# A change to a kernel

A Trainium2 kernel in Tile. Each change is traced through the code before it is run; then its result is given, and at the end why.

## The inputs

From the reference program:

~~~python
D_MODEL = 1024
BATCH = 1
SEQ = 512
DEPTH = 1
GRID_W = 64
CTX_LEN = 256
EPS = 1e-6
N_MOD = 6
SGU_WIDTH = 1024
SGU_CHUNK = 128
SGU_GROUPS = 8
SGU_GROUP_DIM = SGU_WIDTH // SGU_GROUPS
GLA_HEADS = 4
GLA_KEY_DIM = D_MODEL // 2
GLA_VAL_DIM = D_MODEL
GLA_HEAD_K = GLA_KEY_DIM // GLA_HEADS
GLA_HEAD_V = GLA_VAL_DIM // GLA_HEADS
GLA_RANK = 16
GLA_GATE_NORMALIZER = 16.0
GLA_CHUNK = 64
D_FF = 2816
CONV_K = 3
IN_SPLITS = (SGU_WIDTH, SGU_WIDTH, GLA_KEY_DIM, GLA_VAL_DIM, D_MODEL, D_MODEL, GLA_KEY_DIM, GLA_VAL_DIM, 2 * GLA_RANK)
D_IN = sum(IN_SPLITS)
OFF_KVG = sum(IN_SPLITS[:6])
kernel_name = "hybrid_sgu_gla_convglu_prefix_dit"
_drawn_inputs = setup_inputs
def setup_inputs(seed: int = 0) -> dict:
    key = jax.random.key(seed)
    ks = jax.random.split(key, 32)
    def nrm(k, shape, scale):
        return jax.random.normal(k, shape, jnp.float32) * scale
    def gain(k, shape):
        return 1.0 + nrm(k, shape, 0.1)
    D = D_MODEL
    return {
        "x": nrm(ks[0], (BATCH, SEQ, D), 1.0),
        "c": nrm(ks[1], (BATCH, D), 1.0),
        "ctx": nrm(ks[2], (BATCH, CTX_LEN, D), 1.0),
        "c_ctx": nrm(ks[3], (D,), 1.0),
        "w_ada": nrm(ks[4], (DEPTH, D, N_MOD * D), 0.5 * D ** -0.5),
        "b_ada": nrm(ks[5], (DEPTH, N_MOD * D), 0.01),
        "norm1_g": gain(ks[6], (DEPTH, D)),
        "norm2_g": gain(ks[7], (DEPTH, D)),
        "w_in": nrm(ks[8], (DEPTH, D, D_IN), D ** -0.5),
        "sgu_ln_g": gain(ks[9], (DEPTH, SGU_WIDTH)),
        "sgu_ln_b": nrm(ks[10], (DEPTH, SGU_WIDTH), 0.01),
        "sgu_w": nrm(ks[11], (DEPTH, SGU_GROUPS, SGU_CHUNK, SGU_CHUNK), 0.5 * SGU_CHUNK ** -0.5),
        "sgu_b": gain(ks[12], (DEPTH, SGU_GROUPS, SGU_CHUNK)),
        "gla_w2": nrm(ks[13], (DEPTH, 2, GLA_RANK, GLA_KEY_DIM), GLA_RANK ** -0.5),
        "gla_b2": nrm(ks[14], (DEPTH, 2, GLA_KEY_DIM), 0.1),
        "gla_norm_g": gain(ks[15], (DEPTH, GLA_VAL_DIM)),
        "w_br_a": nrm(ks[16], (DEPTH, SGU_WIDTH, D), SGU_WIDTH ** -0.5),
        "w_br_b": nrm(ks[17], (DEPTH, GLA_VAL_DIM, D), GLA_VAL_DIM ** -0.5),
        "w_o": nrm(ks[18], (DEPTH, D, D), D ** -0.5),
        "ffn_w_up": nrm(ks[19], (DEPTH, D, 2 * D_FF), D ** -0.5),
        "ffn_conv_w": nrm(ks[20], (DEPTH, CONV_K, CONV_K, D_FF), 1.0 / CONV_K),
        "ffn_conv_b": nrm(ks[21], (DEPTH, D_FF), 0.01),
        "ffn_w_down": nrm(ks[22], (DEPTH, D_FF, D), D_FF ** -0.5),
        "final_norm_g": gain(ks[23], (D,)),
    }
def setup_inputs(seed=0):
    import zlib
    import numpy as np
    out = dict(_drawn_inputs(seed))
    spreads = {}
    factors = {'ctx': 4.032,
     'c_ctx': 6.136,
     'b_ada': 5.034,
     'sgu_ln_g': 8.0,
     'sgu_ln_b': 64.0,
     'sgu_b': 4.652,
     'gla_w2': 2.708,
     'gla_b2': 8.0,
     'gla_norm_g': 5.028,
     'ffn_conv_b': 31.983}
    for name, (base, spread) in spreads.items():
        noise = np.random.default_rng([zlib.crc32(name.encode()), seed]).standard_normal(out[name].shape)
        drawn = base * np.exp(spread * noise) if base else spread * noise
        out[name] = __import__('jax').numpy.asarray(drawn.astype(out[name].dtype))
    for name, factor in factors.items():
        out[name] = (out[name] * factor).astype(out[name].dtype)
    return out
~~~

## The kernel

This version passes the check below. Parts that the changes do not touch are left out, as marked.

~~~python
from contextlib import ExitStack
import concourse.bass as bass
import concourse.tile as tile
from concourse import mybir
from concourse.masks import make_identity
from concourse._compat import with_exitstack
F32 = mybir.dt.float32
F32R = mybir.dt.float32r
BF16 = mybir.dt.bfloat16
U32 = mybir.dt.uint32
AF = mybir.ActivationFunctionType
ALU = mybir.AluOpType
AX = mybir.AxisListType
P = 128
D = 1024
S = 512
LC = 256
KT = 8
NH = 4
FF = 2816
FT = 22
GW = 64
EPS = 1e-6
O_U, O_VS, O_Q, O_R, O_GA, O_GB, O_K, O_V, O_LR = 0, 1024, 2048, 2560, 3584, 4608, 5632, 6144, 7168
HEAP = 44
LATE = 27
AHEAD = 3
@with_exitstack
def backbone_kernel(
    stack: ExitStack,
    tc: tile.TileContext,
    x, c, ctx, c_ctx, w_ada, b_ada, norm1_g, norm2_g, w_in, sgu_ln_g, sgu_ln_b, sgu_w, sgu_b,
    gla_w2, gla_b2, gla_norm_g, w_br_a, w_br_b, w_o, ffn_w_up, ffn_conv_w, ffn_conv_b,
    ffn_w_down, final_norm_g, out,
):
    nc = tc.nc
    V, A, G, T = nc.vector, nc.scalar, nc.gpsimd, nc.tensor
    cp = stack.enter_context(tc.tile_pool(name="cp", bufs=1))
    wp = stack.enter_context(tc.tile_pool(name="wp", bufs=5))
    hp = stack.enter_context(tc.tile_pool(name="hp", bufs=HEAP))
    lp = stack.enter_context(tc.tile_pool(name="lp", bufs=LATE))
    sp = stack.enter_context(tc.tile_pool(name="sp", bufs=8))
    pm = stack.enter_context(tc.tile_pool(name="pm", bufs=4, space=bass.MemoryType.PSUM))
    pg = stack.enter_context(tc.tile_pool(name="pg", bufs=4, space=bass.MemoryType.PSUM))
    cnt = [0]
    def nm(s):
        cnt[0] += 1
        return f"{s}_{cnt[0]}"
    def heap(shape, dt=F32, s="h"):
        return hp.tile(shape, dt, tag="h", name=nm(s))
    def late(shape, dt=F32, s="l"):
        return lp.tile(shape, dt, tag="l", name=nm(s))
    def small(n, s="s"):
        return sp.tile([P, n], F32, tag=f"sm{n}", name=nm(s))
    def mm():
        return pm.tile([P, 512], F32, tag="mm", name=nm("mm"))
    def gl():
        return pg.tile([P, 512], F32, tag="gl", name=nm("gl"))
    def const(shape, s, dt=F32):
        return cp.tile(shape, dt, tag=s, name=s)
    dma = nc.sync.dma_start
    def traced():
        return nc.cur_bb.bb.instructions
    def in_order(start, *engines):
        last = {}
        for i in traced()[start:]:
            e = i.engine
            if e in engines:
                if e in last:
                    tc.add_manual_dep(i, last[e], mybir.DependencyInfo(
                        mybir.DependencyClass.NoSync, mybir.DependencyReason.DATA), reason="in_order")
                last[e] = i.name
    def behind(start, name):
        for i in traced()[start:]:
            tc.add_manual_dep(i, name, mybir.DependencyInfo(
                mybir.DependencyClass.NoSync, mybir.DependencyReason.DATA), reason="behind")
    def table_for(func):
        name = [i.name for i in traced() if i.engine == nc.scalar.engine][-1]
        start = len(traced())
        A.preload_act_table(func)
        behind(start, name)
    ident = const([P, P], "ident")
    make_identity(nc, ident)
    ones = const([P, P], "ones")
    G.memset(ones, 1.0)
    maskf = const([P, P], "maskf")
    G.affine_select(out=maskf, in_=ones, pattern=[[1, P]], base=0, channel_multiplier=-1,
                    compare_op=ALU.is_ge, fill=0.0)
    maskb = const([P, P], "maskb")
    G.affine_select(out=maskb, in_=ones, pattern=[[-1, P]], base=0, channel_multiplier=1,
                    compare_op=ALU.is_ge, fill=0.0)
    eps_t = const([P, 1], "eps_t")
    G.memset(eps_t, EPS)
    one_t = const([P, 1], "one_t")
    G.memset(one_t, 1.0)
    masks = (maskf.bitcast(U32), maskb.bitcast(U32))
    r8 = lambda ap: ap.rearrange("(a p) -> a p", p=P)
    adma = nc.scalar.dma_start
    A.preload_act_table_set("natural_log_exp_and_others")
    rows_a = late([72, P], s="rows")
    for o, ap in ((0, c[0]), (8, c_ctx), (16, norm1_g[0]), (24, b_ada[0])):
        adma(rows_a[o:o + ap.shape[0] // P, :], r8(ap))
    def tok_load(ap, n, pool):
        tiles = []
        for t in range(n):
            pair = [pool([P, 512], s="xin") for _ in range(2)]
            for hf in range(2):
                dma(pair[hf], ap[t * P:(t + 1) * P, hf * 512:(hf + 1) * 512])
            tiles.append(pair)
        return tiles
    START = len(traced())
    xin = tok_load(x[0], 4, heap)
    specs, loads, last_load = [], [], {}
    def raw_tile(kn, n):
        return wp.tile([P, kn, n], F32, tag="raw", name=nm("raw"), bufs=4)
    def split_new(raw, kn, n):
        wh = wp.tile([P, kn, n], F32R, tag="wh", name=nm("wh"))
        wl = wp.tile([P, kn, n], F32R, tag="wl", name=nm("wl"))
        A.copy(wh, raw)
        V.tensor_tensor(wl, raw, wh.bitcast(F32), op=ALU.subtract)
        return wh, wl
    def w_cols(w, c0, n=P, k0=0, kn=KT, scaled=False):
        ap = w[k0 * P:(k0 + kn) * P, c0:c0 + n].rearrange("(k p) c -> p k c", p=P)
        held = []
        def load():
            held.append(raw_tile(kn, n))
            dma(held[0], ap)
            last_load["cols"] = traced()[-1].name
        def split():
            if not scaled:
                return split_new(held.pop(), kn, n)
            raw = held.pop()
            wh = wp.tile([P, kn, n], F32R, tag="wh", name=nm("wh"))
            wl = wp.tile([P, kn, n], F32R, tag="wl", name=nm("wl"))
            for kk in range(kn):
                g_ = gng[:, k0 + kk:k0 + kk + 1]
                A.mul(wh[:, kk, :], raw[:, kk, :], g_)
                V.scalar_tensor_tensor(wl[:, kk, :], raw[:, kk, :], g_, wh[:, kk, :].bitcast(F32), op0=ALU.mult,
                                       op1=ALU.subtract)
            return wh, wl
        loads.append((len(specs), load))
        specs.append(split)
    def w_wide(w, scaled=False):
        for hf in range(2):
            for k in range(KT // 2):
                w_cols(w, hf * 512, 512, 2 * k, 2, scaled)
    def w_strassen(w, c0, add_b12=False, low_first=False):
        base = len(specs)
        blk = lambda kh, nh, j: w[(4 * kh + 2 * j) * P:(4 * kh + 2 * j + 2) * P, c0 + nh * 512:c0 + nh * 512 + 512]
        raws = {}
        tt = [None, None]
        def load_raw(name, kh, nh, j):
            def load():
                raws[name, j] = raw_tile(2, 512)
                dma(raws[name, j], blk(kh, nh, j).rearrange("(k p) c -> p k c", p=P))
                last_load[name] = traced()[-1].name
            return load
        def add_rows(j, kh, nh):
            for kk in range(2):
                G.dma_start(tt[j][kk], blk(kh, nh, j)[kk * P:(kk + 1) * P, :], accum_op=ALU.add)
        def load_b12(j):
            def load():
                load_raw("b12", 0, 1, j)()
                if add_b12:
                    G.dma_start(raws["b12", j], blk(0, 0, j).rearrange("(k p) c -> p k c", p=P), accum_op=ALU.add)
            return load
        def load_t(j):
            def load():
                tt[j] = [(late if low_first else heap)([P, 512], s="tt") for _ in range(2)]
                start = len(traced())
                for kk in range(2):
                    dma(tt[j][kk], blk(1, 1, j)[kk * P:(kk + 1) * P, :])
                if low_first:
                    behind(start, last_load["cols"])
                add_rows(j, 0, 1)
            return load
        def split_t(j):
            wh = wp.tile([P, 2, 512], F32R, tag="wh", name=nm("wh"))
            wl = wp.tile([P, 2, 512], F32R, tag="wl", name=nm("wl"))
            for kk in range(2):
                A.copy(wh[:, kk, :], tt[j][kk])
                V.tensor_tensor(wl[:, kk, :], tt[j][kk], wh[:, kk, :].bitcast(F32), op=ALU.subtract)
            return wh, wl
        def split_raw(name, j):
            return lambda: split_new(raws.pop((name, j)), 2, 512)
        def split_t2(j):
            def split():
                r11, r12 = raws["b11k", j], raws["b12", j]
                for kk in range(2):
                    V.tensor_tensor(tt[j][kk], tt[j][kk], r11[:, kk, :], op=ALU.add)
                w = split_t(j)
                raws.pop(("b11k", j))
                if not add_b12:
                    V.tensor_tensor(r12, r12, r11, op=ALU.add)
                add_rows(j, 1, 0)
                return w
            return split
        def split_b11(j):
            def split():
                raws["b11k", j] = raws["b11", j]
                return split_new(raws.pop(("b11", j)), 2, 512)
            return split
        js = range(2)
        b21, t1 = [split_raw("b21", j) for j in js], [split_raw("b12", j) for j in js]
        t4 = [lambda j=j: split_t(j) for j in js]
        specs.extend([split_b11(j) for j in js] + [(lambda j=j: split_t(j)) for j in js] + [split_t2(j) for j in js] +
                     (t1 + t4 + b21 if low_first else b21 + t1 + t4) + [split_raw("b22", j) for j in js])
        for o, fs in ((0, [load_raw("b11", 0, 0, j) for j in js]), (2, [load_t(j) for j in js]),
                      (4, [load_b12(j) for j in js]),
                      (10 if low_first else 6, [load_raw("b21", 1, 0, j) for j in js]),
                      (12 if low_first else 10, [load_raw("b22", 1, 1, j) for j in js])):
            loads.extend((base + o + j, fs[j]) for j in js)
    wi = w_in[0]
    for h in range(1, NH):
        if h > 1:
            w_cols(wi, O_V + h * 256, 256, 0, 4)
            w_cols(wi, O_V + h * 256, 256, 4, 4)
        for hh in ((1, 2), (3,), ())[h - 1]:
            w_cols(wi, O_K + hh * P)
            w_cols(wi, O_Q + hh * P)
    for hf in range(2):
        for k in range(KT // 2):
            w_cols(wi, O_VS + hf * 512, 512, 2 * k, 2)
    for j in range(KT):
        w_cols(wi, O_U + j * P)
    w_wide(w_br_a[0])
    w_strassen(wi, O_GA)
    w_strassen(wi, O_GB)
    w_strassen(wi, O_R)
    w_wide(w_br_b[0], scaled=True)
    w_strassen(w_o[0], 0, True, True)
    for f in range(FT):
        w_cols(ffn_w_up[0], f * P)
        w_cols(ffn_w_up[0], FF + f * P)
    splits = {}
    pos = [0, 0, 0]
    def stream_load(upto):
        while pos[0] < len(loads) and loads[pos[0]][0] < upto:
            loads[pos[0]][1]()
            pos[0] += 1
    def stream_split(upto):
        while pos[1] < min(upto, len(specs)):
            i = pos[1]
            stream_load(i + 1)
            splits[i] = specs[i]()
            pos[1] += 1
    def weights(lead=1, ahead=AHEAD):
        i = pos[2]
        pos[2] += 1
        stream_split(i + 1 + lead)
        stream_load(i + 1 + ahead)
        return splits.pop(i)
    GROUPS = (1, 1, 1, 1, 2, 2)
    NG = len(GROUPS)
    G0 = [sum(GROUPS[:i]) for i in range(NG)]
    fv = [tuple(wp.tile([P, 2, 512], dt, tag=tag, name=nm(tag), **kw)
                for tag, dt, kw in (("raw", F32, dict(bufs=4)), ("wh", F32R, {}), ("wl", F32R, {})))
          for _ in range(4)]
    fqk = []
    w_lr = late([P, KT, 32], s="w_lr")
    adma(w_lr, wi[:, O_LR:O_LR + 32].rearrange("(k p) c -> p k c", p=P))
    def ada_load(g):
        wa = []
        cg = GROUPS[g] * P
        nk = 512 // cg
        for kp in range(KT // nk):
            for kind in range(2):
                t_ = (heap if g in (3, 4) else late)([P, nk, cg], s="wa")
                c0 = kind * D + G0[g] * P
                dma(t_, w_ada[0, kp * nk * P:(kp + 1) * nk * P, c0:c0 + cg].rearrange("(k p) c -> p k c", p=P))
                wa.append(t_)
        return wa
    def first_load(i):
        rows = lambda c0, n: wi[2 * i * P:(2 * i + 2) * P, c0:c0 + n].rearrange("(k p) c -> p k c", p=P)
        dma(fv[i][0], rows(O_V, 512))
        raw = heap([P, 2, 2, P], s="qkraw")
        for j, c0 in enumerate((O_Q, O_K)):
            dma(raw[:, j], rows(c0, P))
        fqk.append((raw, late([P, 2, 2, P], F32R, s="qkh"), late([P, 2, 2, P], F32R, s="qkl")))
    was = {0: ada_load(0)}
    first_load(0)
    was[1] = ada_load(1)
    was[2] = ada_load(2)
    first_load(1)
    was[3] = ada_load(3)
    was[4] = ada_load(4)
    first_load(2)
    was[5] = ada_load(5)
    first_load(3)
    cin = tok_load(ctx[0], 2, late)
    in_order(START, nc.sync.engine)
    rows_b = late([40, P], s="rows")
    for o, ap in ((0, norm2_g[0]), (8, sgu_ln_g[0]), (16, sgu_ln_b[0]), (24, gla_norm_g[0])):
        G.dma_start(rows_b[o:o + 8, :], r8(ap))
    G.dma_start(rows_b[32:40, :], gla_b2[0].rearrange("d (h p) -> (d h) p", p=P))
    w2r = []
    for d in range(2):
        raw = late([96, 512], s="w2r")
        G.memset(raw, 0.0)
        for m in range(3):
            G.dma_start(raw[32 * m + 16 * d:32 * m + 16 * d + 16, :], gla_w2[0, d])
        w2r.append(raw)
    bg = []
    def tick(n=1):
        for _ in range(n):
            while bg:
                try:
                    next(bg[0])
                    break
                except StopIteration:
                    bg.pop(0)
    def drain():
        while bg:
            tick()
    def split_act(src, n=512, s="a", lo_pool=heap, hi_pool=heap, eng=None):
        hi = hi_pool([P, n], F32R, s=s + "h")
        lo = lo_pool([P, n], F32R, s=s + "l")
        (eng or V.tensor_copy)(hi, src)
        V.tensor_tensor(lo, src, hi.bitcast(F32), op=ALU.subtract)
        return hi, lo
    def prod_k(ps, w, acts, k, c0, n):
        wh, wl = w
        ah, al = acts[k]
        for i, (a, b) in enumerate(((wh, ah), (wh, al), (wl, ah))):
            T.matmul(ps, a[:, k, :], b[:, c0:c0 + n], start=(k == 0 and i == 0), stop=(k == KT - 1 and i == 2))
    def prod_cm(ps, w, acts, c0=0, n=512):
        for k in range(KT):
            prod_k(ps, w, acts, k, c0, n)
    def prods_cm(pss, ws, acts, c0, n, then=None):
        for k in range(KT):
            ah, al = acts[k]
            steps = [(u, z) for u in range(len(ws)) for z in range(3)]
            if k == 0:
                steps.sort(key=lambda uz: uz[1])
            for u, z in steps:
                wh, wl = ws[u]
                a, b = ((wh, ah), (wl, ah), (wh, al))[z]
                T.matmul(pss[u], a[:, k, :], b[:, c0:c0 + n], start=(k == 0 and z == 0), stop=(k == KT - 1 and z == 2))
            if then:
                then(k)
    def prod_tm(ps, w2, acts, t):
        for k in range(KT):
            wh, wl = w2[k // 4]
            ah, al = acts[k]
            for i, (a, b) in enumerate(((ah, wh), (ah, wl), (al, wh))):
                T.matmul(ps, a[:, t * P:(t + 1) * P], b[:, k % 4, :], start=(k == 0 and i == 0),
                         stop=(k == KT - 1 and i == 2))
    def wide_step(ps, w, acts, t, k):
        wh, wl = w
        ah, al = acts(k, t)
        for i, (a, b) in enumerate(((ah, wh), (ah, wl), (al, wh))):
            T.matmul(ps, a, b[:, k % 2, :], start=(k == 0 and i == 0), stop=(k == KT - 1 and i == 2))
    def of_cols(acts):
        return lambda k, t: [z[:, t * P:(t + 1) * P] for z in acts[k]]
    def of_blocks(acts):
        return lambda k, t: [z[:, (k % 4) * P:(k % 4 + 1) * P] for z in acts[t, k // 4]]
    def wide_half(hf, pss, acts, done, step, lead=4, ahead=AHEAD):
        for k2 in range(KT // 2):
            w = weights(1, ahead)
            for kk in range(2):
                for t in range(4):
                    wide_step(pss[t], w, acts, t, 2 * k2 + kk)
                step()
            if k2:
                stream_split(pos[2] + min(k2 + 1, lead))
        for t in range(4):
            done(hf, t, pss[t])
    def wide_tm(acts, done, step, order=(0, 1, 2, 3)):
        wide_half(0, [mm() for _ in range(4)], acts, done, step)
        ws = [weights() for _ in range(KT // 2)]
        for t in order:
            ps = (mm if t != order[0] else gl)()
            for k in range(KT):
                wide_step(ps, ws[k // 2], acts, t, k)
            done(1, t, ps)
            step()
            step()
    def wide_kk(acts, done, step):
        wide_half(0, [mm() for _ in range(4)], acts, done, step, 2)
        wide_half(1, [gl() for _ in range(4)], acts, done, step, 2, 6)
    def strassen(acts, done, step, low_first=False):
        def prod(ps, name, again):
            for j in range(2):
                wh, wl = weights(3, 6)
                for t in range(2):
                    for kk in range(2):
                        ah, al = acts(name, 2 * j + kk, t)
                        first = j == 0 and kk == 0 and not again
                        for i, (a, b) in enumerate(((ah, wh), (ah, wl), (al, wh))):
                            T.matmul(ps[t], a, b[:, kk, :], start=(first and i == 0),
                                     stop=(j == 1 and kk == 1 and i == 2), skip_group_check=again)
                step()
        pair = lambda pool: [pool() for _ in range(2)]
        a = pair(mm)
# ... lines 395 to 408 left out
        def c11():
            prod(a, "a12", True)
            for t in range(2):
                done(0, t, a[t], 1.0)
        if not low_first:
            c11()
        prod(c, "s1", True)
# ... lines 416 to 426 left out
    def rstd_of(ss, n, dim):
        r = small(n, "rstd")
        A.activation(r, ss, AF.Sqrt, bias=eps_t, scale=1.0 / dim)
        V.reciprocal(r, r)
        return r
    def columns(rows, n, name, bank=mm):
        ps = bank()
        T.transpose(ps[:, :n], rows, ident[:n, :n])
        cols_ = const([P, n], name)
        V.tensor_copy(cols_, ps[:, :n])
        return cols_
# ... lines 438 to 441 left out
    V.tensor_scalar(sg, sg, 1.0, None, op0=ALU.add)
# ... lines 443 to 458 left out
    def norm_sq(pair, hf, ss):
        junk = heap([P, 512], BF16, s="junk")
        A.activation(junk, pair[hf], AF.Square, accum_out=ss[:, hf:hf + 1])
    def rstd_a(ss):
        s1, v, r = small(1, "ss1"), small(1, "v"), small(1, "r")
        V.tensor_tensor(s1, ss[:, 0:1], ss[:, 1:2], op=ALU.add)
        V.tensor_scalar(v, s1, 1.0 / D, EPS, op0=ALU.mult, op1=ALU.add)
        A.activation(r, v, AF.Ln)
        A.activation(r, r, AF.Exp, scale=-0.5)
        return v, r
    def rstd_b(v, r):
        t_ = small(1, "t")
        V.tensor_tensor(t_, r, r, op=ALU.mult)
        V.scalar_tensor_tensor(t_, t_, -0.5, v, op0=ALU.mult, op1=ALU.mult)
        V.scalar_tensor_tensor(r, t_, 1.5, r, op0=ALU.add, op1=ALU.mult)
    def norm_scale(pair, r, split=False):
        V.tensor_scalar(pair[0], pair[0], r, None, op0=ALU.mult)
        if split:
            A.mul(pair[1], pair[1], r)
        else:
            V.tensor_scalar(pair[1], pair[1], r, None, op0=ALU.mult)
    def norm_tiles(tiles, then):
        n = len(tiles)
        ss = [small(2, "ss") for _ in range(n)]
        todo = [(t, hf) for t in range(n) for hf in range(2)]
        sq = lambda: norm_sq(tiles[todo[0][0]], todo[0][1], ss[todo.pop(0)[0]]) if todo else None
        vr = [None] * n
        sq()
# ... lines 487 to 496 left out
    STRICT = len(traced())
    xps = [(mm, gl)[k < 1 or k > 4]() for k in range(KT - 1)]
    def x_turn(ps, t, k):
        T.transpose(ps[:, t * P:(t + 1) * P], xin[t][k // 4][:, (k % 4) * P:(k % 4 + 1) * P], ident)
    fx = [heap([P, S], s="xT") for _ in range(KT)]
    def x_out(k, ps, eng):
        eng(fx[k], ps)
    def x_turns(t):
        if t == 3:
            dot0.extend(ada_dot(0))
            V.tensor_copy(*dot0)
            ada_sel(0, dot0[0])
        for k in range(KT - 1):
            x_turn(xps[k], t, k)
# ... lines 511 to 513 left out
    def first_high(i):
        for raw, wh, _ in (fqk[i], fv[i]):
            A.copy(wh, raw)
    def first_low(i):
        for raw, wh, wl in (fqk[i], fv[i]):
            V.tensor_tensor(wl, raw, wh.bitcast(F32), op=ALU.subtract)
    hx, hc, fc = [], [], []
    def ada_dot(g):
        cg = GROUPS[g] * P
        wa = was.pop(g)
        nk = 512 // cg
        aps = gl()
        for k in range(KT):
            for kind in range(2):
                j = kind + 2 * (k % 2)
                T.matmul(aps[32 * j:32 * j + 32, :cg], cs[:, k, :], wa[2 * (k // nk) + kind][:, k % nk, :],
                         start=(k < 2), stop=(k >= KT - 2), tile_position=(0, 32 * j))
        return [heap([P, cg], s="asb"), aps[:, :cg]]
    def ada_sel(g, asb):
        ng = GROUPS[g]
        k0 = G0[g]
        sel = gl()
        for b in range(ng):
            T.matmul(sel[:, b * 4:b * 4 + 4], asb[:, b * P:(b + 1) * P], selm, start=True, stop=True)
        sv = sel[:, :4 * ng].rearrange("p (b k r) -> p b k r", b=ng, k=2)
        ks = slice(k0, k0 + ng)
        V.tensor_tensor(am[:, ks, :], sv[:, :, 1, :], bsc1[:, ks].unsqueeze(2).to_broadcast([P, ng, 2]), op=ALU.add)
        V.tensor_tensor(am[:, ks, :], am[:, ks, :], n1g[:, ks].unsqueeze(2).to_broadcast([P, ng, 2]), op=ALU.mult)
        V.tensor_tensor(bm_[:, ks, :], sv[:, :, 0, :], bada[:, ks].unsqueeze(2).to_broadcast([P, ng, 2]), op=ALU.add)
    def ada_mod(g):
        k0 = G0[g]
        for k in range(k0, k0 + GROUPS[g]):
            f = fx[k]
            if k == 0:
                A.activation(f, xps[0], AF.Identity, bias=bm_[:, 0, 0:1], scale=am[:, 0, 0:1])
            else:
                V.tensor_scalar(f, f, am[:, k, 0:1], bm_[:, k, 0:1], op0=ALU.mult, op1=ALU.add)
            hx.append(split_act(f, S, "hx", eng=V.tensor_copy if k == k0 else A.copy))
            if k in (4, 6):
                first_high(k // 2)
                first_low(k // 2)
    def ctx_turn(k2):
        ps = gl()
        for kk in range(2):
            k = 2 * k2 + kk
            for t in range(2):
                o = kk * 256 + t * P
                T.transpose(ps[:, o:o + P], cin[t][k // 4][:, (k % 4) * P:(k % 4 + 1) * P], ident)
        return ps
    def ctx_mod(k2, ps):
        f = heap([P, 2, LC], s="hcf")
        hi = heap([P, 2, LC], F32R, s="hch")
        lo = heap([P, 2, LC], F32R, s="hcl")
        for kk in range(2):
            k = 2 * k2 + kk
            A.activation(f[:, kk, :], ps[:, kk * 256:(kk + 1) * 256], AF.Identity, bias=bm_[:, k, 1:2],
                         scale=am[:, k, 1:2])
            fc.append(f[:, kk, :])
            hc.append((hi[:, kk, :], lo[:, kk, :]))
        V.tensor_copy(hi, f)
        V.tensor_tensor(lo, f, hi.bitcast(F32), op=ALU.subtract)
    def lr_stack(dst, ps):
        V.tensor_copy(dst, ps)
        V.tensor_tensor(dst[64:96, :], ps[64:96, :], dst[64:96, :].bitcast(F32), op=ALU.subtract)
    def lr_part(ps, f, k0):
        for k in range(k0, k0 + 4):
            j = 32 * (k % 4)
            T.matmul(ps[j:j + 32, :], w_lr[:, k, :], f[k], start=(k < 4), stop=(k >= 4), tile_position=(0, j))
    def lr_out(dst, sb, n):
        ps = gl()
        T.matmul(ps[:96, :n], sel96.rearrange("p a b -> p (a b)"), sb, start=True, stop=True)
        lr_stack(dst, ps[:96, :n])
    QS = float(P) ** -0.5
    kxs, qxs = {}, {}
    def first_step(i, k, z):
        ah, al = hx[k]
        _, wh, wl = (fqk if i < 2 else fv)[k // 2]
        w, a = ((wh, ah), (wh, al), (wl, ah))[z]
        if i < 2:
            a, b = w[:, i, k % 2, :], a
        else:
            a, b = a[:, (i - 2) * P:(i - 1) * P], w[:, k % 2, :]
        T.matmul(fps[i], a, b, start=(k == 0 and z == 0), stop=(k == KT - 1 and z == 2))
    def first_out(i):
        if i < 2:
            t_ = heap([P, S], s="kq")
            (qxs, kxs)[i][0] = t_
            if i == 0:
                A.mul(t_, fps[0], QS)
            else:
                V.tensor_copy(t_, fps[1])
        else:
            v_out(i - 2, fps[i])
    def v_out(t, ps):
        dst = [[z[:, t % 2, :] for z in (heads[h]["vx"][t // 2] if t < 4 else heads[h]["vc"])] for h in range(2)]
        for h in range(2):
            A.copy(dst[h][0], ps[:, h * 256:(h + 1) * 256])
        for h in range(2):
            V.tensor_tensor(dst[h][1], ps[:, h * 256:(h + 1) * 256], dst[h][0].bitcast(F32), op=ALU.subtract)
    def split_ps(hi, lo, ps):
        A.copy(hi, ps)
        V.tensor_tensor(lo, ps, hi.bitcast(F32), op=ALU.subtract)
    heads = [dict() for _ in range(NH)]
    o_tok = []
    def v_tiles(h):
        heads[h]["vx"] = [[late([P, 2, 256], F32R, s="vx") for _ in range(2)] for _ in range(2)]
        heads[h]["vc"] = [late([P, 2, 256], F32R, s="vc") for _ in range(2)]
    w2s = []
    def w2_stack():
        for raw in w2r:
            st = late([96, 512], F32R, s="w2s")
            V.tensor_copy(st, raw)
            V.tensor_tensor(st[32:64, :], raw[32:64, :], st[32:64, :].bitcast(F32), op=ALU.subtract)
            w2s.append(st)
# ... lines 628 to 644 left out
    AT = {0: 1, 1: 0, 2: 1, 3: 1, 4: 0}
    for k in range(KT):
# ... lines 647 to 682 left out
        if k % 4 == 3:
            lr_part(lrp, fx, k - 3)
    k1 = splits.pop(0)
    pos[2] = 1
    kps = gl()
# ... lines 688 to 706 left out
    def gate_col(h):
        return ([b2[:, d * 4 + h:d * 4 + h + 1] for d in range(2)],
                [w2s[d][:, h * P:(h + 1) * P] for d in range(2)])
    def step_zc(h):
        zc_head(h)
        zc_tail(h)
    def zc_head(h):
        S_ = heads[h]
# ... lines 715 to 725 left out
    def zc_tail(h):
        S_ = heads[h]
        l, m = S_.pop("zc")
        A.activation(l, l, AF.Exp, scale=-1.0)
        A.activation(l, l, AF.Ln, bias=one_t)
        for d in range(2):
            r = slice(None, None, -1 if d == 0 else 1)
            V.tensor_tensor_scan(m[:, d, r], m[:, d, r], l[:, d, r], 0.0, op0=ALU.add, op1=ALU.subtract)
            G.memset(l[:, d, LC - 1:LC] if d == 0 else l[:, d, 0:1], 1.0)
            A.activation(l[:, d, d:LC - 1 + d], m[:, d, 1 - d:LC - d], AF.Exp, scale=1.0 / 16)
        S_["ec"] = l
    def step_zx(h):
        zx_head(h)
        zx_tail(h)
    def zx_head(h):
        S_ = heads[h]
# ... lines 742 to 756 left out
    def zx_tail(h):
        S_ = heads[h]
        lx, mx = S_.pop("zx")
        for t_ in lx:
            A.activation(t_, t_, AF.Exp, scale=-1.0)
# ... lines 762 to 786 left out
    def step_decay(h):
        S_ = heads[h]
        kx, qx, kc = kxs.pop(h), qxs.pop(h), kcs.pop(h)
        v4 = lambda ap: ap.rearrange("p (i t) -> p i t", i=4)
        S_["q"], S_["k"] = [], []
        for d in range(2):
            V.tensor_tensor(S_["ek"][d], v4(kx), S_["ek"][d], op=ALU.mult)
            V.tensor_tensor(S_["eq"][d], v4(qx), S_["eq"][d], op=ALU.mult)
            S_["k"].append(S_["ek"][d])
            S_["q"].append(S_["eq"][d])
        V.tensor_tensor(S_["ec"], S_["ec"], kc.unsqueeze(1).to_broadcast([P, 2, LC]), op=ALU.mult)
    def mm3(ps, a, b, start, stop):
        for z, (p_, q_) in enumerate(((a[0], b[0]), (a[0], b[1]), (a[1], b[0]))):
            T.matmul(ps, p_, q_, start=(start and z == 0), stop=(stop and z == 2))
    def step_z(h):
        zx_head(h)
        zc_head(h)
        zx_tail(h)
        zc_tail(h)
        step_decay(h)
    def step_transpose(h):
        S_ = heads[h]
# ... lines 809 to 824 left out
    def step_scores(h):
        S_ = heads[h]
        for d in range(2):
            sc = gl()
            for i in range(4):
                T.matmul(sc[:, i * P:(i + 1) * P], S_["k"][d][:, i, :], S_["q"][d][:, i, :], start=True, stop=True)
            V.copy_predicated(pmask[d], masks[d].unsqueeze(1).to_broadcast([P, 4, P]),
                              sc.rearrange("p (i t) -> p i t", i=4))
        pt = heap([P, 512], s="pt")
        V.tensor_tensor(pt.rearrange("p (i t) -> p i t", i=4), pmask[0], pmask[1], op=ALU.add)
        S_["pt"] = split_act(pt, s="pt", lo_pool=late, hi_pool=late, eng=A.copy)
        S_["qs"] = [split_act(z.rearrange("p i t -> p (i t)"), s="q", lo_pool=late, hi_pool=late, eng=A.copy) for z in S_["q"]]
    def split_st(pair, raw):
        A.copy(pair[0], raw)
        V.tensor_tensor(pair[1], raw, pair[0].bitcast(F32), op=ALU.subtract)
    def step_s0(h):
        S_ = heads[h]
# ... lines 842 to 854 left out
    def step_u(h, n0, n1):
        S_ = heads[h]
# ... lines 857 to 863 left out
                V.tensor_tensor(raw, u[:, :256], S_["raw", d], op=ALU.add)
# ... lines 865 to 867 left out
    def step_o(h, part):
        S_ = heads[h]
# ... lines 870 to 882 left out
    def hook():
        if hooks:
            f = hooks.pop(0)
            f[0](*f[1:])
    kcs = {}
    def ctx_k(h, part):
        ps = mm()
        for k in range(KT):
            wh, wl = part(k)
            ah, al = hc[k]
            for i, (a, b) in enumerate(((wh, ah), (wh, al), (wl, ah))):
                T.matmul(ps[:, :LC], a, b, start=(k == 0 and i == 0), stop=(k == KT - 1 and i == 2))
        kcs[h] = heap([P, LC], s="kc")
        A.copy(kcs[h], ps[:, :LC])
        hook()
    def o_tiles(h):
        heads[h]["o"] = [late([P, 2, 256], s="o") for _ in range(2)]
        o_tok.append(heads[h]["o"])
    def x_unit(store, h):
        w = weights()
        ps = mm()
        prod_cm(ps, w, hx)
        store[h] = heap([P, S], s="kq")
        if store is qxs:
            A.mul(store[h], ps, QS)
        else:
            V.tensor_copy(store[h], ps)
        hook()
        return lambda k: [z[:, k, :] for z in w]
    def v_units(h):
        v_tiles(h)
        w2 = weights(), weights()
        for t in range(6):
            ps = mm()
            prod_tm(ps[:, :256], w2, hx if t < 4 else hc, t % 4)
            dst = heads[h]["vx"][t // 2] if t < 4 else heads[h]["vc"]
            split_ps(*(z[:, t % 2, :] for z in dst), ps[:, :256])
            hook()
    def steps(h):
        if h + 1 < NH:
            rest = [(step_u, h, 0, 3), (step_z, h + 1), (lambda: None,)]
        else:
            rest = [(step_u, h, n, n + 1) for n in range(3)]
        return [(step_transpose, h), (step_scores, h), (step_s0, h)] + rest + [(step_o, h, 0), (step_o, h, 1)]
# ... lines 927 to 969 left out
    def sgu_turn(i):
        ps = gl()
        for g in range(4):
            T.transpose(ps[:, g * P:(g + 1) * P], sw[i][:, g, :], ident)
        V.tensor_copy(swT[i], ps)
    def sgu_bias(i):
        ps = gl()
        T.matmul(ps, ones, swT[i], start=True, stop=True)
        for g in range(4):
            V.scalar_tensor_tensor(sgb[i][:, g, :], ps[:, g * P:(g + 1) * P],
                                   lnb[:, 4 * i + g:4 * i + g + 1], sgb[i][:, g, :], op0=ALU.mult, op1=ALU.add)
# ... lines 981 to 984 left out
    def vs_done(hf, t, ps):
        vraw[hf][t] = late([P, 512], s="vr")
        A.activation(vraw[hf][t], ps, AF.Gelu)
        V.bn_stats(stats[:, t, hf, :], vraw[hf][t])
# ... lines 989 to 1002 left out
    def vs_norm(g):
        for t in range(4):
            A.activation(vsn[g][:, t, :], vraw[g // 4][t][:, (g % 4) * P:(g % 4 + 1) * P], AF.Identity,
                         bias=vnb[:, t:t + 1], scale=vrs[:, t:t + 1])
# ... lines 1007 to 1009 left out
    def ada2(kinds):
# ... lines 1011 to 1028 left out
        for (ah, al), (kind, j, _) in zip(parts, todo_):
# ... lines 1030 to 1036 left out
            else:
                t_ = heap([P, 4, P], s="dg")
                V.tensor_tensor(t_, ps.rearrange("p (b r) -> p b r", b=4),
                                ident.unsqueeze(1).to_broadcast([P, 4, P]), op=ALU.mult)
                if kind not in cols:
                    cols[kind] = const([P, 8], "col_" + kind)
                V.reduce_sum(cols[kind][:, j * 4:j * 4 + 4], t_, axis=AX.X)
# ... lines 1044 to 1050 left out
    def conv_cols(i):
        ps = gl()
        T.transpose(ps[:, :110], crow[i], ident[:110, :110])
        V.tensor_copy(ccol[:, i * 110:(i + 1) * 110], ps[:, :110])
# ... lines 1055 to 1058 left out
    def sgu_part(j, ug):
        ps = gl()
        for t in range(4):
            T.matmul(ps[:, t * P:(t + 1) * P], vsn[j][:, t, :], swT[j // 4][:, j % 4, :], start=True, stop=True)
        s_ = heap([P, 4, P], s="sg")
        V.scalar_tensor_tensor(s_, ps.rearrange("p (t r) -> p t r", t=4), lng[:, j:j + 1],
                               sgb[j // 4][:, j % 4, :].unsqueeze(1).to_broadcast([P, 4, P]), op0=ALU.mult, op1=ALU.add)
        V.tensor_tensor(ug, s_.rearrange("p t r -> p (t r)"), ug, op=ALU.mult)
        a_act.append(split_act(ug, s="a", eng=A.copy))
    prev = None
    vs_norm(0)
    for j in range(KT):
# ... lines 1071 to 1074 left out
        A.activation(ug, ps, AF.Gelu)
        if prev is not None:
            sgu_part(*prev)
        prev = (j, ug)
# ... lines 1079 to 1123 left out
    def turn(src, dst, key, bank, lo_pool=heap):
        def go():
            ps = bank()
            for kk in range(4):
                T.transpose(ps[:, kk * P:(kk + 1) * P], src[:, kk * P:(kk + 1) * P], ident)
            dst[key] = split_act(ps, s="tr", eng=A.copy, lo_pool=lo_pool)
        return go
    def do(n=1):
        for _ in range(n):
            if todo:
                todo.pop(0)()
    def br_a_done(hf, t, ps):
        br[t][hf] = late([P, 512], s="br")
        A.copy(br[t][hf], ps)
    summing = hx_sums()
    count = [0]
    def br_a_step():
        count[0] += 1
        if count[0] > KT:
            ada_bank[0] = mm
        if count[0] % 2:
            next(summing)
        else:
            tick(3 if count[0] <= KT else 4)
    wide_kk(of_cols(a_act), br_a_done, br_a_step)
    a_act.clear()
    def ga_done(hf, t, src, sign):
        sg_ = src if sign < 0 and t > 1 else heap([P, 512], s="sga")
        A.activation(sg_, src, AF.Sigmoid, scale=sign)
        V.tensor_tensor(br[t][hf], br[t][hf], sg_, op=ALU.mult)
# ... lines 1154 to 1157 left out
    def gb_done(hf, t, src, sign):
        gb[t][hf] = src if sign < 0 and t > 1 else heap([P, 512], s="sgb")
        A.activation(gb[t][hf], src, AF.Sigmoid, scale=sign)
    os_ = [[None] * 2 for _ in range(4)]
    scale_todo = [(t, hf) for hf in range(2) for t in (0, 1, 2, 3)]
    def o_scale():
        if scale_todo:
            t, hf = scale_todo.pop(0)
            os_[t][hf] = late([P, 512], s="os")
            for q in range(2):
                h = 2 * hf + q
                A.mul(os_[t][hf][:, q * 256:(q + 1) * 256], o_tok[h][t // 2][:, t % 2, :], ors[:, h, t:t + 1])
    strassen(of_sums, gb_done, o_scale)
    ob = {}
    def r_done(hf, t, src, sign):
        sr = heap([P, 512], s="sr")
        A.activation(sr, src, AF.Sigmoid, scale=sign)
        V.tensor_tensor(sr, os_[t][hf], sr, op=ALU.mult)
        if sign > 0:
            V.tensor_tensor(sr, src, sr, op=ALU.mult)
        else:
            V.scalar_tensor_tensor(sr, src, sign, sr, op0=ALU.mult, op1=ALU.mult)
        todo.append(turn(sr, ob, (t, hf), mm if hf == 0 and t < 2 or hf and t > 1 else gl))
    count[0] = 0
    def r_step():
        count[0] += 1
        if count[0] > 10:
            do()
# ... lines 1186 to 1190 left out
    def mg_turn(t, hf):
        s_, u, f_ = gb[t][hf], t % 2, lambda z: z.bitcast(F32)
        def split(name, src, scale=1.0):
            hi, lo = heap([P, 512], F32R, s="mh"), heap([P, 512], F32R, s="ml")
            if scale == 1.0:
                A.copy(hi, src)
                V.tensor_tensor(lo, src, f_(hi), op=ALU.subtract)
            else:
                A.mul(hi, src, scale)
                V.scalar_tensor_tensor(lo, src, scale, f_(hi), op0=ALU.mult, op1=ALU.subtract)
            mg[name, u] = hi, lo
        def go():
# ... lines 1203 to 1216 left out
            elif t > 1:
                split("a22", ps)
                d, q = mf.pop(("a21", u)), mf["a11", u]
                V.tensor_tensor(d, ps, d, op=ALU.subtract)
                V.tensor_tensor(q, q, d, op=ALU.add)
                split("s2", q, -1.0)
                split("s1", d)
            else:
                split("a12", ps)
                q = mf.pop(("a11", u))
                V.tensor_tensor(q, q, ps, op=ALU.subtract)
                split("s4", q)
        return go
    def br_b_done(hf, t, ps):
        s_ = gb[t][hf]
        V.tensor_tensor(s_, ps, s_, op=ALU.mult)
        V.tensor_tensor(s_, s_, br[t][hf], op=ALU.add)
        if hf:
            todo.append(mg_turn(t, hf))
        elif t > 1:
            todo.extend([mg_turn(t, 0), mg_turn(t - 2, 0)])
    count[0] = 0
    def br_b_step():
        count[0] += 1
        if count[0] > 1:
            do()
        tick(2)
# ... lines 1244 to 1247 left out
    V.tensor_tensor(am2, am2, n2g, op=ALU.mult)
    bm2 = cols["sh"]
    x1 = []
    def x1_load():
        start = len(traced())
        for t in range(4):
            row = []
            for hf in range(2):
                t_ = late([P, 512], s="x1")
                dma(t_, x[0, t * P:(t + 1) * P, hf * 512:(hf + 1) * 512])
                row.append(t_)
            x1.append(row)
        behind(start, last_load["b12"])
    ss2 = const([P, 4, 2], "ss2")
    h2 = [(heap([P, S], F32R, s="h2h"), heap([P, S], F32R, s="h2l")) for _ in range(KT)]
    def norm2_root(t):
        s_ = small(1, "n2s")
        V.reduce_sum(s_, ss2[:, t, :], axis=AX.X)
        return rstd_of(s_, 1, D)
    xs_t = {}
    def norm2_xs(ts, rs):
        for t in ts:
            xs_t[t] = [heap([P, 512], s="xs") for _ in range(2)]
        for hf in range(2):
            for t, r in zip(ts, rs):
                A.mul(xs_t[t][hf], x1[t][hf], r)
    def norm2_part(hf, k2):
# ... lines 1275 to 1281 left out
        for kk in range(2):
# ... lines 1283 to 1288 left out
            A.activation(fk, pk, AF.Identity, bias=bm2[:, k:k + 1], scale=am2[:, k:k + 1])
            if not on_act:
                V.tensor_copy(hh, fk)
            V.tensor_tensor(hl, fk, hh.bitcast(F32), op=ALU.subtract)
    def wo_gate(hf, t, src):
        tmp = late([P, 512], s="yt")
        V.tensor_tensor(tmp, src, bc_g["g1", hf], op=ALU.mult)
        return tmp
    def wo_add(hf, t, tmp, sign):
        V.tensor_tensor(x1[t][hf], x1[t][hf], tmp, op=ALU.add if sign > 0 else ALU.subtract)
    def wo_sq(hf, t, tmp):
        A.activation(tmp, x1[t][hf], AF.Square, accum_out=ss2[:, t, hf:hf + 1])
# ... lines 1301 to 1318 left out
    def low_norm():
        sq = [(0, 0), (0, 1), (1, 0), (1, 1)]
        root = []
        for k2 in range(4):
# ... lines 1323 to 1326 left out
            if k2:
                for hf, t in ([], sq[:2], sq[2:3], sq[3:])[k2]:
                    wo_sq(hf, t, tmps.pop((hf, t)))
        root = [norm2_root(t) for t in range(2)]
        norm2_xs((0, 1), root)
    count[0] = 0
    def wo_step():
        count[0] += 1
        if count[0] == 1:
            x1_load()
            table_for(AF.Sqrt)
        if count[0] == 14:
            stream_split(pos[2] + 4)
        do()
# ... lines 1341 to 1343 left out
    def token_sums(p):
        e, o = flat(gact[2 * p]), flat(gact[2 * p + 1])
        s = late([P, 2, 256], s="s12")
        if p % 2 == 0:
            s4.append(late([P, 2, 256], s="s4"))
        V.tensor_tensor(s[:, 0, :], o[:, 256:], e[:, 256:], op=ALU.subtract)
        V.tensor_tensor(s[:, 1, :], s[:, 0, :], e[:, :256], op=ALU.add)
        V.tensor_tensor(e[:, 256:], e[:, :256], e[:, 256:], op=ALU.subtract)
        V.tensor_tensor(s4[-1][:, p % 2, :], s[:, 1, :], o[:, :256], op=ALU.subtract)
        s12.append(s)
# ... lines 1354 to 1377 left out
    def conv_part(f, pa, pv):
        for _ in conv_steps(f, pa, pv):
            pass
    ws = [weights(0) for _ in range(4)]
    pss = [mm() for _ in range(4)]
    def high_norm(k):
        if k == 6:
            stream_split(pos[2] + 1)
            norm2_part(0, 0)
        if k == 7:
            for k2 in range(1, 4):
                norm2_part(0, k2)
# ... lines 1390 to 1395 left out
    NP = FT // 2
# ... lines 1397 to 1399 left out
    def d_raw(kind, p):
        if kind == "b22":
            t_ = heap([P, 512], s="b22")
            dma(t_, tokens(2 * p + 1)[:, 512:])
            G.dma_start(t_, tokens(2 * p)[:, 512:], accum_op=ALU.add)
        else:
            t_ = wp.tile([P, 2, 512], F32, tag="raw", name=nm("raw"), bufs=4)
            dma(t_, tokens(2 * p + (kind == "rb")).rearrange("p (a c) -> p a c", c=512))
        dq[kind, p] = t_
# ... lines 1409 to 1412 left out
    def d_load(upto):
        while dpos[0] < min(upto, len(dloads)):
            d_raw(*dloads[dpos[0]])
            dpos[0] += 1
    def d_pair():
        return tuple(wp.tile([P, 2, 512], F32R, tag=tag, name=nm(tag)) for tag in ("wh", "wl"))
    def split_into(wh, wl, raw):
        A.copy(wh, raw)
        V.tensor_tensor(wl, raw, wh.bitcast(F32), op=ALU.subtract)
    t2, ops = {}, {}
    def x_prep(p):
        d_load(2 * p + 7)
        ra, b22 = dq.pop(("ra", p)), dq["b22", p]
        t2[p] = heap([P, 512], s="t2")
        w = d_pair()
# ... lines 1428 to 1437 left out
    def t_prep(kind, ps_):
        w = d_pair()
        for j, p in enumerate(ps_):
            src = dq.pop(("b22", p)) if kind == "t3" else t2[p]
            split_into(w[0][:, j, :], w[1][:, j, :], src)
        return w
    t4_pos = [0]
    def t4_sums(upto):
        while t4_pos[0] < min(upto, NP):
            p = t4_pos[0]
            G.dma_start(t2[p], tokens(2 * p + 1)[:, :512], accum_op=ALU.add)
            t4_pos[0] += 1
    def rb_prep(p):
        d_load(2 * NP + p + 3)
        t4_sums(p + 4)
        rb = dq.pop(("rb", p))
        w = d_pair()
        split_into(*w, rb)
# ... lines 1456 to 1464 left out
    def down(ps, act, t, w, j, first, last, c0=0, n=512, again=False):
        gh, gl_ = act
        for i, (a, b) in enumerate(((gh, 0), (gh, 1), (gl_, 0))):
            T.matmul(ps, a[:, t * P:(t + 1) * P], w[b][:, j, c0:c0 + n], start=(first and i == 0),
                     stop=(last and i == 2), skip_group_check=again)
# ... lines 1470 to 1473 left out
    NX = len(units)
# ... lines 1475 to 1477 left out
    TAIL = groups[-2][0]
    tw = {}
    LEAD = 2
    def prep(i):
        if i < len(units):
            kind, g = units[i]
            tw[i] = x_prep(g[0]) if kind == "x" else rb_prep(g[0]) if kind == "rb" else t_prep(kind, g)
# ... lines 1485 to 1504 left out
    def out_add(pv, hf, t, c0, n):
        tmp = late([P, n], s="yt")
        xv = x1[t][hf][:, c0:c0 + n]
        V.tensor_tensor(tmp, pv, bc_g["g2", hf][:, c0:c0 + n], op=ALU.mult)
        V.tensor_tensor(xv, xv, tmp, op=ALU.subtract if hf else ALU.add)
        return tmp, xv
    def out_step(pv, hf, t, c0, n, part):
        tmp, xv = out_add(pv, hf, t, c0, n)
        A.activation(tmp, xv, AF.Square, accum_out=ss3[:, t, part:part + 1])
    def first_half(pv, hf, t):
        out_step(pv, hf, t, 0, 512, 0)
        xg[t] = late([P, 512], s="xg")
        V.tensor_tensor(xg[t], x1[t][hf], fng[hf], op=ALU.mult)
    root = {}
    def out_root(t, before):
        b_, r = small(1, "n3b"), small(1, "n3r")
        if before > 1:
            V.reduce_sum(b_, ss3[:, t, :before], axis=AX.X)
            V.tensor_scalar(b_, b_, 1.0 / D, EPS, op0=ALU.mult, op1=ALU.add)
        else:
            V.tensor_scalar(b_, ss3[:, t, 0:1], 1.0 / D, EPS, op0=ALU.mult, op1=ALU.add)
        A.activation(r, ss3[:, t, before:before + 1], AF.Sqrt, bias=b_, scale=1.0 / D)
        root[t] = r
    def out_first(t, hf):
        A.mul(xg[t], xg[t], root[t])
        adma(out[0, t * P:(t + 1) * P, (1 - hf) * 512:(2 - hf) * 512], xg[t])
    def out_last(t, hf):
        V.scalar_tensor_tensor(x1[t][hf], x1[t][hf], root[t], fng[hf], op0=ALU.mult, op1=ALU.mult)
        dma(out[0, t * P:(t + 1) * P, hf * 512:(hf + 1) * 512], x1[t][hf])
# ... lines 1534 to 1536 left out
    def steps_x(i, only=None):
        kind, g = units[i]
        for name, act, j in ((("p1", "a11", 0), ("p5", "s1", 1)) if kind == "x" else
                             ((("p7", "s3", None),) if kind == "t3" else (("p6", "s2", None),))):
            if only and name != only:
                continue
            for jj, p in enumerate(g):
                for t in range(2):
                    down(bank[name][t], ops[act, p], t, tw[i], jj if j is None else j, p == 0, p == NP - 1)
    def steps_r(i, only=None):
        kind, g = units[i]
        for name, act, j in ((("p1", "a12", 0), ("p5", "s4", 1)) if kind == "rb" else (("p7", "a22", None),)):
            if only and name != only:
                continue
            for jj, p in enumerate(g):
                for t in range(2):
                    down(bank[name][t], ops[act, p], t, tw[i], jj if j is None else j, False, True, again=True)
# ... lines 1554 to 1580 left out
    MAIN = len(units) - 5
# ... lines 1582 to 1631 left out
_INS = ['x', 'c', 'ctx', 'c_ctx', 'w_ada', 'b_ada', 'norm1_g', 'norm2_g', 'w_in', 'sgu_ln_g', 'sgu_ln_b', 'sgu_w',
        'sgu_b', 'gla_w2', 'gla_b2', 'gla_norm_g', 'w_br_a', 'w_br_b', 'w_o', 'ffn_w_up', 'ffn_conv_w', 'ffn_conv_b',
        'ffn_w_down', 'final_norm_g']
_OUTS = [((1, 512, 1024), 'float32')]
def kernel(**inputs):
# ... lines 1637 to 1643 left out
    for name in _INS:
        a = _np.ascontiguousarray(inputs[name])
        arrays[f"in_{name}_dram"] = a
        args.append(nc.dram_tensor(f"in_{name}_dram", a.shape, _mybir.dt.from_np(a.dtype), kind="ExternalInput").ap())
    for i, (shape, dtype) in enumerate(_OUTS):
        dt = _mybir.dt.from_np(_np.dtype(dtype))
        args.append(nc.dram_tensor(f"out_{i}_dram", shape, dt, kind="ExternalOutput").ap())
# ... lines 1651 to 1656 left out
~~~

## The check

Each version is built for the chip and then run in the instruction-level simulator with its race detector on. The run must end, and the outputs must be finite and agree with the reference within bounds. A version can fail by a data race, a semaphore race, a deadlock, NaN or inf, wrong values, a read of memory that it has not written, or a refusal by the build. The simulator fills memory that was never written with NaN and refuses most reads of bytes that still belong to an earlier tile. Tile gives a tile its slot at its first write; tiles of one tag take their slots in the order in which the code first writes them, while other ready work may be reordered; a deadlock over slots is found when the kernel is built.

## Change 1, to the kernel above

~~~diff
--- before.py
+++ after.py
@@ -36,7 +36,7 @@
     nc = tc.nc
     V, A, G, T = nc.vector, nc.scalar, nc.gpsimd, nc.tensor
     cp = stack.enter_context(tc.tile_pool(name="cp", bufs=1))
-    wp = stack.enter_context(tc.tile_pool(name="wp", bufs=5))
+    wp = stack.enter_context(tc.tile_pool(name="wp", bufs=4))
     hp = stack.enter_context(tc.tile_pool(name="hp", bufs=HEAP))
     lp = stack.enter_context(tc.tile_pool(name="lp", bufs=LATE))
     sp = stack.enter_context(tc.tile_pool(name="sp", bufs=8))
@@ -185,13 +185,12 @@
             return lambda: split_new(raws.pop((name, j)), 2, 512)
         def split_t2(j):
             def split():
-                r11, r12 = raws["b11k", j], raws["b12", j]
+                r11, r12 = raws.pop(("b11k", j)), raws["b12", j]
+                if not add_b12:
+                    V.tensor_tensor(r12, r12, r11, op=ALU.add)
                 for kk in range(2):
                     V.tensor_tensor(tt[j][kk], tt[j][kk], r11[:, kk, :], op=ALU.add)
                 w = split_t(j)
-                raws.pop(("b11k", j))
-                if not add_b12:
-                    V.tensor_tensor(r12, r12, r11, op=ALU.add)
                 add_rows(j, 1, 0)
                 return w
             return split
~~~

### Trace

1. The diff, in order.
- `wp` goes from `bufs=5` to `bufs=4`. Tag `raw` passes its own `bufs=4`, so only the SBUF tags `wh` and `wl` lose a slot. No PSUM bank or shape changes.
- `split_t2` pops `("b11k", j)` at its start and moves `V.tensor_tensor(r12, r12, r11, op=ALU.add)` ahead of the two `tt` additions and `split_t(j)`. It touches tag `raw` and the dict `raws`.

2. Does the moved addition change values? `r11` is only read. The additions write `tt[j][kk]`, and the moved line writes `r12`, so neither reads the other's result. For j=0 and j=1 the b12 loads are registered at `base+4+j`, and `stream_load(i + 1)` traces them before spec `base+4+j` runs. `r12` is split later at `base+8+j`, after the sum. With `add_b12=True` the line is skipped as before. The values hold.

3. Does the early pop lose a buffer? `r11` is held locally, and nothing after it looks up `b11k` for that j. The release follows tile accesses, and both reads of `r11` remain. With b11 and b12 filling four `raw` slots, b21 waits for b11; that release does not wait for the new `wh` slot of `split_t2`. This hunk closes clean.

4. Does Strassen fit four pairs? `weights(3, 6)` at i calls `stream_split(i + 4)`, so pairs i..i+3 exist before the products of i: four. The next call comes after those products. `wide_half` splits up to `pos[2] + 4` after the products of i, giving i+1..i+4: four. Both fit exactly.

5. `wide_tm`: `ws = [weights() for _ in range(KT // 2)]` takes i..i+3, and the last call has lead 1, tracing split i+4. That is a fifth pair before the final products read `ws[0]`. Its `A.copy(wh, raw)` must wait for those products. The following `done` calls write other tags and do not read pair i+4, so free reordering lets them pass. This alone is a stall unless an order is imposed.

6. The up-projection: four `weights(0)` pairs, then `high_norm` at k=6 calls `stream_split(pos[2] + 1)`, again a fifth, before `norm2_part(0, 0)`. If the same `ws` serve the low tokens afterwards, the fifth copy waits on products needing norm work traced behind it on ACT. Reordering could pass that too, and the deciding calls are omitted.

7. Start of the kernel: `fv` creates four tiles each of `wh` and `wl`. `first_high(i)` and `first_low(i)` write them; i=2 and 3 come at k=4 and 6. After the k loop stands `k1 = splits.pop(0)` with `pos[2] = 1`. So spec 0 was split earlier, which took a fifth pair. With five slots the count was 4+1; with four, pair 0 needs `fv[0]` released.

8. When is `fv[0]` last read? `first_step(i, k, z)` uses `fv[k // 2]` for i≥2, so `fv[0]` serves k=0 and 1, and `fv[3]` k=6 and 7. `v_out` has the branch `if t < 4 else heads[h]["vc"]`, so context rows of heads 0 and 1 pass through it. `weights` provides no V pair for those heads: the spec loop starts V at `h > 1`. Their context V therefore has to come from `fv`, contracting all eight k with `hc`. The reading lines are omitted, but `hc` is complete only after the pop, while split 0 exists before it.

9. Can other work go ahead of the blocked copy? Reordering would allow it. However, `STRICT = len(traced())` is taken before this section, and the only printed use of such a start is `in_order(start, *engines)` or `behind`, which fix an order by NoSync edges. If ACT is among the engines, `A.copy(wh, raw)` of pair 0 stands before later ACT work such as `A.activation(f[:, kk, :], ...)` in `ctx_mod` and the `A.copy` in `v_out`. The context V products need `hc`, hence that ACT work; the slot needs those products. That closes a cycle. The call using `STRICT` is omitted, so the engines are not confirmed.

10. Weighing. The moved addition is sound, and fewer slots save space. The live count reaches five in at least three places, and the first in the kernel sits under a forced order. Slot waits keep data correct, so races or wrong values do not follow. The likeliest first failure is a slot cycle found at build; a pass would rest on ordering that leaves the fifth `A.copy(wh, raw)` free to slip behind the last reads of `fv[0]`.

Verdict before the run: it deadlocks (chance of passing: 30 in 100).

### Result

The version deadlocked.

~~~text
DeadlockException: Deadlock detected!
Tile raw_248_1140 (needed by I-1141, InstDMACopy from kernel.py::127) is waiting for a slot of tag 'raw' of pool 'wp' (bufs=4); all of that tag's slots are held by raw_179_770, raw_241_1126, raw_244_1132, raw_247_1138.
Tile wh_180_772 (needed by I-774, InstTensorCopy from kernel.py::119) is waiting for a slot of tag 'wh' of pool 'wp' (bufs=4); all of that tag's slots are held by wh_11_114, wh_14_117, wh_17_120, wh_20_123.
If the tiles on a line above must be live at the same time, raise bufs= for their tag or give some of them another tag.
  line 1650, in kernel: with _tile.TileContext(nc) as tc:
~~~

## Why change 1 failed

Another version passed the same check. Against the failing version:

~~~diff
--- before.py
+++ after.py
@@ -36,7 +36,7 @@
     nc = tc.nc
     V, A, G, T = nc.vector, nc.scalar, nc.gpsimd, nc.tensor
     cp = stack.enter_context(tc.tile_pool(name="cp", bufs=1))
-    wp = stack.enter_context(tc.tile_pool(name="wp", bufs=4))
+    wp = stack.enter_context(tc.tile_pool(name="wp", bufs=5))
     hp = stack.enter_context(tc.tile_pool(name="hp", bufs=HEAP))
     lp = stack.enter_context(tc.tile_pool(name="lp", bufs=LATE))
     sp = stack.enter_context(tc.tile_pool(name="sp", bufs=8))
~~~

The pool `wp` was cut to `bufs=4`, and tags `wh` and `wl` take that default. Before the k loop, `fv` creates four tiles of each tag; the message lists `wh_11_114`, `wh_14_117`, `wh_17_120` and `wh_20_123` as the holders, which by count and place are most likely those four. The first weight split, whose result `k1 = splits.pop(0)` takes, needs a fifth: `wh_180_772`, waited for by I-774, an InstTensorCopy, the `A.copy(wh, raw)` of `split_new`. It cannot get a slot until one of the four is released.

Its source, likely `raw_179_770`, still holds a `raw` slot because that copy has not run. Three later `raw` tiles, likely stuck behind the same blocked splits, hold the rest, so `raw_248_1140`, needed by the DMA I-1141, waits as well.

Why `fv` is not released first rests on omitted lines: likely its remaining reads need work ordered behind I-774. The message names the full tags, not that edge.

The rule comes from the message: tiles live at the same time need that many slots. The repair, `bufs=5` in the `wp` line, supplies the fifth slot and cures the cycle. The moved `r12` addition and the early `pop` stay in the passing version, so they are not the cause. Tile finds the cycle during the build, so no program is made.

The trace in hindsight. Steps 7 to 9 decided it: 4+1 tiles of `wh` against four slots, with the fifth copy blocked. The message confirms the four holders and I-774.

Step 8's late context read of `fv` and step 9's forced order through `STRICT` rest on omitted lines; the result fits them but does not name the edge. Step 3's finding that the early pop is sound is settled, since the passing version keeps it. The fifth pairs in steps 5 and 6 were not reached as first failure; whether either alone would stall with four slots is not run. With `bufs=5` the passing version has neither stall.

To carry over. When a pool's default `bufs` is lowered, list the tags that inherit it and count the tiles live together at each phase, including ones created outside the usual helper, such as `fv` here, plus the one split ahead.
